# A change to a kernel

A Trainium2 kernel in raw Bass. Each change is traced through the code before it is run; then its result is given, and at the end why.

## The inputs

From the reference program:

~~~python
D_MODEL = 1024
BATCH = 1
SEQ = 1024
DEPTH = 1
MEM_LEN = 256
MLA_HEADS = 8
QK_NOPE_DIM = 64
QK_ROPE_DIM = 32
V_HEAD_DIM = 64
Q_LORA_RANK = 384
KV_LORA_RANK = 256
MLA_OUT = MLA_HEADS * V_HEAD_DIM
CONV_GROUPS = 8
CONV_DIM = 512
CONV_WIDTH = 3
GROUP_DIM = 64
MIX_WIDTH = MLA_OUT + CONV_DIM
IN_PROJ_COLS = Q_LORA_RANK + KV_LORA_RANK + QK_ROPE_DIM + 3 * CONV_DIM
ROPE_THETA = 10000.0
Q_BLOCK = 128
X_HEADS = 4
X_HEAD_DIM = D_MODEL // X_HEADS
PEER_HEADS = 8
PEER_KEYS = 128
PEER_EXPERTS = PEER_KEYS * PEER_KEYS
PEER_QDIM = 128
PEER_TOPK = 16
PEER_BLOCK = 128
EPS = 1e-6
kernel_name = 'hybrid_mla_shortconv_memxattn_peer'
_drawn_inputs = setup_inputs
def setup_inputs(seed: int = 0) -> dict:
    key = jax.random.key(seed)
    ks = iter(jax.random.split(key, 32))
    f32 = jnp.float32
    def nrm(shape, scale):
        return jax.random.normal(next(ks), shape, f32) * scale
    def gain(shape):
        return 1.0 + 0.02 * jax.random.normal(next(ks), shape, f32)
    L = DEPTH
    x = jax.random.normal(next(ks), (BATCH, SEQ, D_MODEL), f32)
    mem = jax.random.normal(next(ks), (BATCH, MEM_LEN, D_MODEL), f32)
    offs = jax.random.randint(next(ks), (BATCH, 1), 0, 1024, dtype=jnp.int32)
    positions = offs + jnp.arange(SEQ, dtype=jnp.int32)[None, :]
    return {
        'x': x,
        'mem': mem,
        'positions': positions,
        'g_mix': gain((L, D_MODEL)),
        'w_in': nrm((L, D_MODEL, IN_PROJ_COLS), D_MODEL ** -0.5),
        'g_q': gain((L, Q_LORA_RANK)),
        'w_uq': nrm((L, Q_LORA_RANK, MLA_HEADS * (QK_NOPE_DIM + QK_ROPE_DIM)), Q_LORA_RANK ** -0.5),
        'g_kv': gain((L, KV_LORA_RANK)),
        'w_ukv': nrm((L, KV_LORA_RANK, MLA_HEADS * (QK_NOPE_DIM + V_HEAD_DIM)), KV_LORA_RANK ** -0.5),
        'conv_w': nrm((L, CONV_WIDTH, CONV_DIM), CONV_WIDTH ** -0.5),
        'g_out': gain((L, MIX_WIDTH)),
        'w_o': nrm((L, MIX_WIDTH, D_MODEL), MIX_WIDTH ** -0.5),
        'g_x': gain((L, D_MODEL)),
        'g_mem': gain((L, D_MODEL)),
        'w_xq': nrm((L, D_MODEL, D_MODEL), D_MODEL ** -0.5),
        'w_xkv': nrm((L, D_MODEL, 2 * D_MODEL), D_MODEL ** -0.5),
        'w_xo': nrm((L, D_MODEL, D_MODEL), D_MODEL ** -0.5),
        'g_ffn': gain((L, D_MODEL)),
        'w_pq': nrm((L, D_MODEL, PEER_HEADS * PEER_QDIM), D_MODEL ** -0.5),
        'sub_keys': nrm((L, PEER_HEADS, 2, PEER_KEYS, PEER_QDIM // 2), (PEER_QDIM // 2) ** -0.5),
        'u_experts': nrm((L, PEER_EXPERTS, D_MODEL), D_MODEL ** -0.5),
        'v_experts': nrm((L, PEER_EXPERTS, D_MODEL), PEER_HEADS ** -0.5),
        'g_final': gain((D_MODEL,)),
    }
def setup_inputs(seed=0):
    import zlib
    import numpy as np
    out = dict(_drawn_inputs(seed))
    spreads = {}
    factors = {'g_q': 3.173, 'g_out': 2.716, 'g_x': 8.0, 'g_mem': 8.0, 'g_ffn': 22.886, 'g_final': 7.96}
    for name, (base, spread) in spreads.items():
        noise = np.random.default_rng([zlib.crc32(name.encode()), seed]).standard_normal(out[name].shape)
        drawn = base * np.exp(spread * noise) if base else spread * noise
        out[name] = __import__('jax').numpy.asarray(drawn.astype(out[name].dtype))
    for name, factor in factors.items():
        out[name] = (out[name] * factor).astype(out[name].dtype)
    return out
~~~

## The kernel

This version passes the check below. Parts that the changes do not touch are left out, as marked.

~~~python
import math
from contextlib import ExitStack
import concourse.bass as bass
from concourse import mybir
F32 = mybir.dt.float32
BF16 = mybir.dt.bfloat16
U32 = mybir.dt.uint32
I32 = mybir.dt.int32
ALU = mybir.AluOpType
ACT = mybir.ActivationFunctionType
AX_X = mybir.AxisListType.X
P = 128
SEQ = 1024
D = 1024
KT = D // P
BLOCKS = SEQ // P
MEM = 256
HEADS = 8
NOPE, ROPE, VDIM = 64, 32, 64
HALF = ROPE // 2
QK = NOPE + ROPE
QRANK, KVRANK = 384, 256
# ... lines 23 to 28 left out
PHEADS, PKEYS, PDIM = 8, 128, 64
TOPK = 16
EXPERTS = PHEADS * TOPK
# ... lines 32 to 37 left out
HALFC = 512
HB = 2
NG = BLOCKS // HB
GT = HB * P
# ... lines 42 to 47 left out
PAIRS = SEQ * TOPK * PHEADS // P // 2
BLOCK_PAIRS = EXPERTS // 2
# ... lines 50 to 53 left out
LEAD = 16
PARTS = [(0, 0, 1), (0, 1, 1), (0, 2, 2), (0, 4, 4)] + [(b, hd, HHALF) for b in range(1, BLOCKS) for hd in (0, HHALF)]
PART_AT = {(b * EXPERTS + hd * TOPK) // 2: n for n, (b, hd, _) in enumerate(PARTS)}
# ... lines 57 to 62 stand in the diff
G_COLS = 4 * KT + QT + KVT
# ... lines 64 to 76 left out
C_CQ, C_CKVR, C_CONV, C_UQ, C_UKV, C_HEAD, C_O, C_A, C_B, C_PQ, C_KEYS = 0, 2, 4, 10, 12, 13, 16, 20, 24, 28, 30
# ... lines 78 to 86 left out
    for kind, part in FOLDS:
# ... lines 88 to 128 left out
    for kind, part in FOLDS:
# ... lines 130 to 136 left out
        for stage in ("gc", "hx", "gb"):
# ... lines 138 to 140 left out
        for stage in ("wo", "ca", "cb"):
# ... lines 142 to 165 left out
def layer_kernel(nc, w, out):
    ctx = ExitStack()
    with ctx:
# ... lines 169 to 172 left out
        def sem(name):
            return ctx.enter_context(nc.semaphore(name))
# ... lines 175 to 189 left out
        cos_t = own("cos_t", [P, BLOCKS, HALF])
        sin_t = own("sin_t", [P, BLOCKS, HALF])
# ... lines 192 to 198 left out
        eps = own("eps", [P, 3])
        ss = own("ss", [P, 16])
        std = own("std", [P, 24])
# ... lines 202 to 212 left out
        grin = own("grin", [P, PHEADS])
# ... lines 214 to 217 left out
        dots = own("dots", [P, 4, 2])
        gelu = own("gelu", [P, 4, 2])
        weight = own("weight", [P, 4, 2])
        idx = own("idx", [P, 2, EXPERTS], U32)
        gate = own("gate", [P, 2, EXPERTS])
# ... lines 223 to 247 left out
        T = own("T", [P, KT, GT])
# ... lines 249 to 251 left out
        T2 = own("T2", [P, KT, GT])
# ... lines 253 to 256 left out
        qT = at("qT", s0, [QK, HEADS, GT])
# ... lines 258 to 277 left out
        ang = at("ang", r0 + 32, [P, 4, BLOCKS, HALF])
# ... lines 279 to 282 left out
        ps = ctx.enter_context(nc.psum_tensor("ps", [P, 8, HALFC], F32))
# ... lines 284 to 295 left out
        angle_set = sem("angle_set")
        sincos_set = sem("sincos_set")
# ... lines 298 to 323 left out
        hn_set = sem("hn_set")
# ... lines 325 to 334 stand in the diff
        mm_set = sem("mm_set")
# ... lines 336 to 369 left out
        def part_gates(part):
            b, hd, heads = PARTS[part]
            return gate[:, b % 2, hd * TOPK:(hd + heads) * TOPK]
        def own_rows(n):
            return n // ROWS_A_TURN * OWN + min(n % ROWS_A_TURN, OWN)
        def take(gen, n=1):
            for _ in range(n):
                if gen is not None:
                    next(gen, None)
# ... lines 379 to 506 left out
        def _(act):
            def root(dst, src, width, times=1.0, bias=0):
                return act.activation(dst, src, ACT.Sqrt, bias=eps[:, bias:bias + 1], scale=times / width)
            def load_h(b):
                act.wait_ge(h_parked, 16 * (b // HB + 1))
                if b >= 2:
# ... lines 513 to 528 stand in the diff
                        act.wait_ge(sums_out, b)
                        act.activation(junk[:], acc_v[:, (b - 1) % 2, :], ACT.Square, accum_out=fss[:, (b - 1) % 2:(b - 1) % 2 + 1])
                        act.drain()
                        root(fstd[:, (b - 1) % 2:(b - 1) % 2 + 1], fss[:, (b - 1) % 2:(b - 1) % 2 + 1], D).then_inc(froot_set, 1)
# ... lines 533 to 550 stand in the diff
                    if kind == "kv":
# ... lines 552 to 571 left out
            def enter(g):
# ... lines 573 to 577 left out
# ... lines 578 to 588 stand in the diff
                    for m in range(n):
# ... lines 590 to 609 stand in the diff
                for b in range(HB + 1):
# ... lines 611 to 623 stand in the diff
                                           scale=rinv[:, 4 + HB + b:5 + HB + b])
                            act.activation(vals_n[:, 4 * s:4 * s + 4, b, :], kv[:, :, NOPE:], ACT.Copy,
                                           scale=rinv[:, 4 + HB + b:5 + HB + b]).then_inc(act_out, 1)
# ... lines 627 to 639 stand in the diff
# ... lines 640 to 646 left out
                def turned(i, part):
# ... lines 648 to 654 left out
                    act.copy(probT[:, i % 2, first:first + m], ps[:, 4, 0:m]).then_inc(pt_set, 1)
                def heads_out(half):
                    act.wait_ge(weigh_set, g * HH + 8 * half + 8)
# ... lines 658 to 661 left out
# ... lines 662 to 668 stand in the diff
# ... lines 669 to 671 left out
                    if 3 <= i < HH + 3:
# ... lines 673 to 695 stand in the diff
                        ins = act.activation(xprobs[:, b, hd * MEM:(hd + 1) * MEM],
                                             bank(g, "ca", i)[:, hh * MEM:(hh + 1) * MEM], ACT.Exp,
# ... lines 698 to 739 stand in the diff
                act.activation(junk[:], memx[:, m, :], ACT.Square, accum_out=ss[:, 12 + m:13 + m])
# ... lines 741 to 746 stand in the diff
            for g in range(1, NG):
# ... lines 748 to 750 left out
        def _(pe):
# ... lines 752 to 756 left out
            def turn(part, stage, i, src, tiles=4, rows=P):
                dst = open_bank(part, stage, i)
                for k in range(tiles):
# ... lines 760 to 767 stand in the diff
# ... lines 768 to 771 left out
                        pe.wait_ge(diag_set, m + 1)
# ... lines 773 to 777 left out
            def spaced(work, units, steps):
                at_step = [(u + 1) * steps // units - 1 for u in range(units)]
                def step(n):
                    take(work, at_step.count(n))
                return step
            def project(g, stage, i, c, src, b, step):
                dst = open_bank(g, stage, i)
                for q in range(2):
                    chunk_in(pe, chunk_no(g, c + q))
                    for k in range(4):
                        mm = pe.matmul(dst, src[:, 4 * q + k, tokens(b)],
                                       chunk(chunk_no(g, c + q))[:, k * HALFC:(k + 1) * HALFC],
                                       start=(q == 0 and k == 0), stop=(q == 1 and k == 3))
                        if q == 1 and k == 3:
                            mm.then_inc(bank_set, 1)
                        step(4 * q + k)
            def features(g, stage, i, cols, step):
                dst = open_bank(g, stage, i)
                for m, (c, col, width) in enumerate(cols):
                    for q in range(2):
                        chunk_in(pe, chunk_no(g, c + q))
                        for k in range(4):
                            mm = pe.matmul(dst[:, m * GT:(m + 1) * GT],
                                           chunk(chunk_no(g, c + q))[:, k * width + col:k * width + col + P],
                                           T[:, 4 * q + k, :], start=(q == 0 and k == 0), stop=(q == 1 and k == 3))
                            if m == len(cols) - 1 and q == 1 and k == 3:
                                mm.then_inc(bank_set, 1)
                            step(8 * m + 4 * q + k)
# ... lines 806 to 808 left out
            def folds():
                for n, (kind, part) in enumerate(FOLDS):
# ... lines 811 to 828 left out
                    for q in range(2):
                        for k in range(4):
# ... lines 831 to 837 left out
                            else:
                                for dt in range(2):
                                    first = dt * D + q * HALFC
                                    mm = pe.matmul(dst, xvT[:, (2 * part + k // 2) * 2 + dt, k % 2 * P:(k % 2 + 1) * P],
                                                   chunks[k // 2][:, first:first + HALFC], start=(dt == 0), stop=(dt == 1))
# ... lines 843 to 856 stand in the diff
                        first = k % 4 * (KVRANK + ROPE) + KVRANK
                        mm = pe.matmul(dst[:, b * ROPE:(b + 1) * ROPE], T[:, k, tokens(b)],
# ... lines 859 to 867 stand in the diff
# ... lines 868 to 871 left out
                mm.then_inc(bank_set, 1)
                for stage, c in (("hx", C_CONV + 2), ("gb", C_CONV + 4)):
                    for i in range(2):
                        features(g, stage, i, [(c, (2 * i + m) * P, HALFC) for m in range(2)], spaced(work, ROOM[stage], 16))
                emptied(pe, g, "c", 2)
                for b in range(HB + 1):
                    if b < HB:
                        for s in range(2):
                            dst = open_bank(g, "q", 2 * b + s)
                            chunk_in(pe, chunk_no(g, C_UQ + s))
                            for k in range(QT):
                                mm = pe.matmul(dst[:, 0:QRANK], lat[:, k, tokens(b)],
# ... lines 884 to 890 stand in the diff
                            for k in range(KVT):
                                first = k * D + s * HALFC
                                mm = pe.matmul(dst, lat[:, QT + k, tokens(b)],
# ... lines 894 to 900 stand in the diff
                            .then_inc(bank_set, 1)
                    if b:
                        pe.wait_ge(qk_set, g * HB + b)
# ... lines 904 to 913 stand in the diff
# ... lines 914 to 952 left out
                for i in range(HH + 4):
                    if i < HH:
# ... lines 955 to 966 stand in the diff
                pe.wait_ge(yc_set, (g + 1) * 4)
# ... lines 968 to 991 stand in the diff
                    turn(g, "nT", i, lambda k: hn[:, bb % 3, (4 * (i % 2) + k) * P:(4 * (i % 2) + k + 1) * P])
                emptied(pe, g, "nT", 2 * HB - 1)
                keys = chunk(chunk_no(g, C_KEYS))
# ... lines 995 to 1001 stand in the diff
# ... lines 1002 to 1004 left out
                        for hd in range(4 * j, 4 * j + 4):
                            for c in range(2):
                                mm = pe.matmul(banks[c][:, hd % 4 * PKEYS:(hd % 4 + 1) * PKEYS],
                                               T2[c * PDIM:(c + 1) * PDIM, hd, tokens(b)],
# ... lines 1009 to 1015 stand in the diff
# ... lines 1016 to 1024 left out
        def _(dve):
# ... lines 1026 to 1114 left out
            def normalise_gates(part):
                heads = PARTS[part][2]
                g3 = part_gates(part).rearrange("p (h k) -> p h k", h=heads)
                dve.wait_ge(gate_exp, part + 1)
                dve.tensor_reduce(gsum[:, 0:heads], g3, AX_X, ALU.add)
# ... lines 1120 to 1127 stand in the diff
                dve.tensor_tensor(acc_v[:, b % 2, :], acc_v[:, b % 2, :], acc, ALU.add).then_inc(sums_out, 1)
# ... lines 1129 to 1137 left out
            def product(n):
                b, k = n // EXPERTS, n % EXPERTS
                dve.wait_ge(rows_in[n % RR], 16 * (n // RR + 1))
                dve.tensor_tensor_reduce(out=rows[n % RR][:, 0:D], in0=rows[n % RR][:, 0:D], in1=hn[:, b % 3, :], scale=1.0,
                                         scalar=0.0, op0=ALU.mult, op1=ALU.add,
                                         accum_out=dots[:, n // 2 % 4, n % 2:n % 2 + 1]).then_inc(dot_set, 1)
            def add_row(n):
# ... lines 1145 to 1151 stand in the diff
                                         scalar=weight[:, n // 2 % 4, n % 2:n % 2 + 1], in1=acc_v[:, b % 2, :],
                                         op0=ALU.mult, op1=ALU.add).then_inc(ax_set, 1)
# ... lines 1154 to 1159 left out
            def piece(upto):
# ... lines 1161 to 1177 stand in the diff
                    if p >= BLOCK_PAIRS and at_pair == 1:
# ... lines 1179 to 1194 stand in the diff
                    yield
# ... lines 1196 to 1206 left out
                dve.tensor_tensor(T[:, 4 * q:4 * q + 4, tokens(b)], bank(g, "xT", i).rearrange("p (k t) -> p k t", k=4),
                                  gains(G_MIX + 4 * q, 4), ALU.mult).then_inc(dve_out, 1)
            def folds():
                for n, (kind, part) in enumerate(FOLDS):
# ... lines 1211 to 1220 left out
                    for q in range(2):
# ... lines 1222 to 1224 left out
                        for k in (1, 3):
                            i = 8 * part + 4 * q + k
                            filled(dve, "m", kind, i)
                            if kind == "a":
                                dve.tensor_scalar(fold[q][:, k, :], bank("m", kind, i),
                                                  gcol[:, G_X + 4 * q + k:G_X + 4 * q + k + 1], None, ALU.mult).then_inc(dve_out, 1)
                            else:
                                dve.tensor_copy(fold[q][:, k, :], bank("m", kind, i)).then_inc(dve_out, 1)
            def add_to_h(g, stage, i):
                half, b = i // HB, i % HB
                filled(dve, g, stage, i)
                dve.tensor_tensor(h[:, b, half_cols(half)], h[:, b, half_cols(half)], bank(g, stage, i), ALU.add)\
# ... lines 1237 to 1255 stand in the diff
                                      bank(g, "hx", i).rearrange("p (m t) -> p m t", m=2), ALU.mult).then_inc(dve_out, 1)
# ... lines 1257 to 1266 left out
                    dve.drain()
# ... lines 1268 to 1274 stand in the diff
                def turned_pairs(b):
# ... lines 1276 to 1291 left out
                def group_roots(b):
# ... lines 1293 to 1296 left out
                    for m in range(2 * b, 2 * b + 2):
                        dve.scalar_tensor_tensor(out=T2[:, 4 + m, :], in0=T2[:, 4 + m, :],
                                                 scalar=gcol[:, G_OUT + 4 + m:G_OUT + 5 + m], in1=gsq[:, m, :],
# ... lines 1300 to 1309 stand in the diff
                def biggest(i):
                    n = key_blocks(g, i) * P
# ... lines 1312 to 1318 stand in the diff
                for b in range(HB):
                    dve.tensor_reduce(oss[:, b, :], osq[:, b, :].rearrange("p (h d) -> p h d", h=HEADS), AX_X, ALU.add)
                dve.tensor_tensor(ostd[:], rsum[:], rsum[:], ALU.mult)
# ... lines 1322 to 1328 stand in the diff
                for b in range(HB):
# ... lines 1330 to 1332 left out
                for b in range(HB):
                    filled(dve, g, "oT", b)
# ... lines 1335 to 1343 stand in the diff
                    emptied(dve, g, "ca", HB + b)
# ... lines 1345 to 1347 left out
                    dve.tensor_tensor(x4, x4, xrin[:, b, :].unsqueeze(2).to_broadcast([P, XHEADS, MEM]), ALU.mult)\
# ... lines 1349 to 1355 stand in the diff
                    dve.drain()
                    dve.tensor_scalar(xbias[:, b, 2 * half:2 * half + 2], xmx[:, b, 2 * half:2 * half + 2],
# ... lines 1358 to 1369 stand in the diff
                dve.wait_ge(gffn_in, 16 * (g + 1))
# ... lines 1371 to 1378 stand in the diff
            dve.wait_ge(consts_in, 16 * 3)
# ... lines 1380 to 1403 left out
            for i in range(4):
                m, q = i // 2, i % 2
                filled(dve, "m", "mT", i)
                dve.tensor_tensor(memT[:, 4 * q:4 * q + 4, m * P:(m + 1) * P], bank("m", "mT", i).rearrange("p (k t) -> p k t", k=4),
                                  gains(G_MEM + 4 * q, 4), ALU.mult).then_inc(dve_out, 1)
            scale_x(0)
            folds()
# ... lines 1411 to 1418 stand in the diff
# ... lines 1419 to 1428 left out
    gate_b, gate_c, hx = (w_in[:, at[i]:at[i + 1]] for i in (2, 3, 4))
# ... lines 1430 to 1457 left out
~~~

## The check

Each version is built for the chip and then run in the instruction-level simulator with its race detector on. The run must end, and the outputs must be finite and agree with the reference within bounds. A version can fail by a data race, a semaphore race, a deadlock, NaN or inf, wrong values, a read of memory that it has not written, or a refusal by the build. The simulator fills memory that was never written with NaN and refuses most reads of bytes that still belong to an earlier tile. The race detector takes semaphore waits and drains, with what follows from them, as order. Queue order serves between TensorE's matmuls and transposes, except in the row-tile case below; on another engine it does not order a compute instruction's write after an earlier compute instruction's read, whatever the distance. It also counts as data races, when nothing orders them, two engines on one PSUM bank and 32-partition quadrant, reads included; two matmuls from different row tiles of one tiling mode into one bank and quadrant; and two Pool instructions in which different Q7 cores both read or both write the same 16 partitions, the cores being counted from each operand's start partition. A wait on an engine's compute instruction covers its earlier compute instructions. Most reads of SBUF or PSUM bytes last written under another tensor's name are refused, padding included.

## Change 1, to the kernel above

~~~diff
--- before.py
+++ after.py
@@ -57,6 +57,8 @@
 PARTS_BEFORE = [sum(first < b for first, *_ in PARTS) for b in range(BLOCKS + 1)]
 ROOM = {"x": 3, "xT": 1, "c": 3, "kr": 1, "gc": 3, "hx": 3, "gb": 3, "q": 1, "kv": 1, "qT": 1, "head": 1, "oT": 1,
         "wo": 3, "hT": 2, "ca": 3, "pT": 2, "cb": 3, "nT": 2, "pq": 3, "ps": 1}
+FEWER = {"x": 3, "gc": 1, "hx": 1, "gb": 1, "wo": 1, "pT": 1, "nT": 2}
+ROOMS = [ROOM] + [dict((stage, n - (FEWER.get(stage, 0) if g == 1 else 0)) for stage, n in ROOM.items()) for g in range(1, NG)]
 POOL_CONSTS = 23
 LATENTS = [(0, 2), (2, 1), (3, 2)]
 G_MIX, G_Q, G_KV, G_OUT, G_X, G_MEM = 0, KT, KT + QT, KT + QT + KVT, 2 * KT + QT + KVT, 3 * KT + QT + KVT
@@ -325,10 +327,10 @@
         h_parked = sem("h_parked")
         gate_in = sem("gate_in")
         gate_exp = sem("gate_exp")
+        gate_set = sem("gate_set")
         idx_set = sem("idx_set")
         rows_in = [sem(f"rows_in{s}") for s in range(RR)]
         dot_set = sem("dot_set")
-        ge_set = sem("ge_set")
         av_set = sem("av_set")
         ax_set = sem("ax_set")
         diag_set = sem("diag_set")
@@ -513,16 +515,13 @@
                     act.wait_ge(out_stored[b % 2], 16 * (b // 2))
                 act.dma_start(acc_v[:, b % 2, :], h_park[b]).then_inc(h_in[b % 2], 16)
             def row_work():
-                for _ in range(LEAD - 1):
-                    yield
+                def exp_gates(part):
+                    act.wait_ge(gate_in, part + 1)
+                    act.activation(part_gates(part), part_gates(part), ACT.Exp).then_inc(gate_exp, 1)
                 load_h(0)
-                yield
+                exp_gates(0)
                 for p in range(PAIRS + 5):
                     b, at_pair = p // BLOCK_PAIRS, p % BLOCK_PAIRS
-                    if p in PART_AT:
-                        part = PART_AT[p]
-                        act.wait_ge(gate_in, part + 1)
-                        act.activation(part_gates(part), part_gates(part), ACT.Exp).then_inc(gate_exp, 1)
                     if at_pair == BLOCK_PAIRS - 8 and b + 1 < BLOCKS:
                         load_h(b + 1)
                     if at_pair == 2 and b:
@@ -533,18 +532,25 @@
                     if at_pair == 4 and b:
                         act.wait_ge(out_set, b)
                         act.dma_start(out[(b - 1) * P:b * P, :], acc_v[:, (b - 1) % 2, :]).then_inc(out_stored[(b - 1) % 2], 16)
-                    if 1 <= p <= PAIRS:
-                        act.wait_ge(av_set, p)
-                        for n in (2 * p - 2, 2 * p - 1):
+                    if p < PAIRS:
+                        for r in range(2):
+                            n, k = 2 * p + r, 2 * at_pair + r
+                            act.wait_ge(dot_set, n + 1)
+                            act.activation(gelu[:, p % 4, r:r + 1], dots[:, p % 4, r:r + 1], ACT.Gelu_apprx_tanh)
+                            if r == 0 and p in PART_AT:
+                                act.wait_ge(gate_set, PART_AT[p] + 1)
+                            act.drain()
+                            act.activation(weight[:, p % 4, r:r + 1], gelu[:, p % 4, r:r + 1], ACT.Copy,
+                                           scale=gate[:, b % 2, k:k + 1]).then_inc(av_set, 1)
                             if n % ROWS_A_TURN < OWN:
                                 m = own_rows(n)
                                 if m >= DIAGS:
                                     act.wait_ge(mm_set, m - DIAGS + 1)
+                                act.drain()
                                 act.activation(diag[:, m % DIAGS, :], ident[:], ACT.Copy,
-                                               scale=weight[:, (p - 1) % 4, n % 2:n % 2 + 1]).then_inc(diag_set, 1)
-                    if p < PAIRS:
-                        act.wait_ge(dot_set, 2 * p + 2)
-                        act.activation(gelu[:, p % 4, :], dots[:, p % 4, :], ACT.Gelu_apprx_tanh).then_inc(ge_set, 1)
+                                               scale=weight[:, p % 4, r:r + 1]).then_inc(diag_set, 1)
+                    if p + 1 in PART_AT:
+                        exp_gates(PART_AT[p + 1])
                     yield
             def folds():
                 for n, (kind, part) in enumerate(FOLDS):
@@ -578,11 +584,11 @@
                 root(std[:, 0:HB], ss[:, 0:HB], D).then_inc(root_set, 1)
             def front(g, work):
                 if g:
-                    take(work, ROOM["x"])
+                    take(work, ROOMS[g]["x"])
                     enter(g)
-                    take(work, 2 * HB * ROOM["xT"])
+                    take(work, 2 * HB * ROOMS[g]["xT"])
                 for i, (first, n) in enumerate(LATENTS):
-                    take(work, ROOM["c"])
+                    take(work, ROOMS[g]["c"])
                     filled(act, g, "c", i)
                     two = bank(g, "c", i)[:, 0:n * GT].rearrange("p (m t) -> p m t", m=n)
                     act.activation(sq[:, first:first + n, :], two, ACT.Square).then_inc(sq_set, 1)
@@ -590,20 +596,20 @@
                         ins = act.activation(lat[:, first + m, :], two[:, m, :], ACT.Copy,
                                              scale=gcol[:, G_Q + first + m:G_Q + first + m + 1])
                     ins.then_inc(act_out, 1)
-                take(work, ROOM["kr"])
+                take(work, ROOMS[g]["kr"])
                 filled(act, g, "kr", 0)
                 act.copy(krs[:].rearrange("p b r -> p (b r)"), bank(g, "kr", 0)[:, 0:HB * ROPE]).then_inc(act_out, 1)
                 for i in range(2):
-                    take(work, ROOM["gc"])
+                    take(work, ROOMS[g]["gc"])
                     filled(act, g, "gc", i)
                     act.copy(gcb[:, 2 * i:2 * i + 2, :].rearrange("p m t -> p (m t)"), bank(g, "gc", i)).then_inc(act_out, 1)
                 filled(act, g, "ss", 0)
                 both = bank(g, "ss", 0)
                 root(std[:, 4:4 + HB], both[:, 0:HB], QRANK, QK, 1)
                 root(std[:, 4 + HB:4 + 2 * HB], both[:, HB:2 * HB], KVRANK).then_inc(act_out, 1)
-                take(work, 2 * ROOM["hx"])
+                take(work, 2 * ROOMS[g]["hx"])
                 for i in range(2):
-                    take(work, ROOM["gb"])
+                    take(work, ROOMS[g]["gb"])
                     emptied(act, g, "gb", i)
                     act.activation(gsq[:, 2 * i:2 * i + 2, :], T2[:, 4 + 2 * i:6 + 2 * i, :], ACT.Square).then_inc(gsq_set, 1)
                 act.wait_ge(latr_set, g + 1)
@@ -611,13 +617,13 @@
                     if b < HB:
                         tile = qk[b % 2]
                         for s in range(2):
-                            take(work, ROOM["q"])
+                            take(work, ROOMS[g]["q"])
                             filled(act, g, "q", 2 * b + s)
                             act.activation(tile[:, 4 * s:4 * s + 4, :],
                                            bank(g, "q", 2 * b + s)[:, 0:QRANK].rearrange("p (h d) -> p h d", h=4),
                                            ACT.Copy, scale=rinv[:, 4 + b:5 + b]).then_inc(act_out, 1)
                         for s in range(2):
-                            take(work, ROOM["kv"])
+                            take(work, ROOMS[g]["kv"])
                             filled(act, g, "kv", 2 * b + s)
                             kv = bank(g, "kv", 2 * b + s).rearrange("p (h d) -> p h d", h=4)
                             act.activation(tile[:, HEADS + 4 * s:HEADS + 4 * s + 4, 0:NOPE], kv[:, :, 0:NOPE], ACT.Copy,
@@ -627,13 +633,13 @@
                         filled(act, g, "gss", b)
                         root(gsq[:, 2 * b:2 * b + 2, :].rearrange("p m t -> p (m t)"), bank(g, "gss", b), GDIM).then_inc(act_out, 1)
                     if b:
-                        take(work, ROOM["qT"])
+                        take(work, ROOMS[g]["qT"])
                         for s in range(2):
                             i = 2 * (b - 1) + s
                             filled(act, g, "qT", i)
                             act.copy(qT[:, 4 * s:4 * s + 4, tokens(b - 1)],
                                      bank(g, "qT", i)[0:QK, :].rearrange("p (h t) -> p h t", h=4)).then_inc(act_out, 1)
-                        take(work, ROOM["qT"])
+                        take(work, ROOMS[g]["qT"])
                         for s in range(2):
                             i = 2 * (b - 1) + s
                             filled(act, g, "kT", i)
@@ -662,7 +668,7 @@
                     act.activation(osq[:, :, cols].rearrange("p b (q d) -> p b q d", q=4), src, ACT.Square).then_inc(o_out, 1)
                 for i in range(HH + 5):
                     if i < HH + 4:
-                        take(work, ROOM["head"])
+                        take(work, ROOMS[g]["head"])
                     if i >= 12 and (i - 12) % 8 == 0:
                         heads_out((i - 12) // 8)
                     if 3 <= i < HH + 3:
@@ -673,23 +679,23 @@
                         turned(i - 3, 1)
                 act.wait_ge(oss_set, g + 1)
                 act.activation(orin[:], ostd[:], ACT.Sqrt, scale=1.0 / VDIM).then_inc(root_set, 1)
-                take(work, HB * ROOM["oT"])
+                take(work, HB * ROOMS[g]["oT"])
                 for i in range(2 * HB):
-                    take(work, ROOM["wo"])
+                    take(work, ROOMS[g]["wo"])
                     if i >= HB:
                         emptied(act, g, "wo", i)
                         act.drain()
                         act.activation(junk[:], h[:, i - HB, :], ACT.Square, accum_out=ss[:, 4 + i - HB:5 + i - HB])
                 act.drain()
                 root(std[:, 12:12 + HB], ss[:, 4:4 + HB], D, XDIM, 2).then_inc(root_set, 1)
-                take(work, ROOM["hT"])
+                take(work, ROOMS[g]["hT"])
                 for i in range(2 * HB):
                     filled(act, g, "hT", i)
                     act.copy(T[:, 4 * (i % 2):4 * (i % 2) + 4, tokens(i // 2)],
                              bank(g, "hT", i).rearrange("p (k t) -> p k t", k=4)).then_inc(act_out, 1)
                 for i in range(2 * HB):
                     half, b = i // HB, i % HB
-                    take(work, ROOM["ca"])
+                    take(work, ROOMS[g]["ca"])
                     act.wait_ge(xmax_set, g * 2 * HB + i + 1)
                     for hh in range(2):
                         hd = 2 * half + hh
@@ -698,42 +704,40 @@
                                              bias=xbias[:, b, hd:hd + 1], scale=rinv[:, 12 + b:13 + b],
                                              accum_out=xsum[:, b, hd:hd + 1])
                     ins.then_inc(act_out, 1)
-                take(work, ROOM["pT"])
+                take(work, ROOMS[g]["pT"])
                 for i in range(2 * HB):
                     filled(act, g, "pT", i)
                     act.copy(T2[:, 4 * (i % 2):4 * (i % 2) + 4, tokens(i // 2)],
                              bank(g, "pT", i).rearrange("p (k t) -> p k t", k=4)).then_inc(act_out, 1)
                 for i in range(2 * HB):
-                    take(work, ROOM["cb"])
+                    take(work, ROOMS[g]["cb"])
                     if i >= HB:
                         emptied(act, g, "cb", i)
                         act.drain()
                         act.activation(junk[:], h[:, i - HB, :], ACT.Square, accum_out=ss[:, 8 + i - HB:9 + i - HB])
                 act.drain()
                 root(std[:, 16:16 + HB], ss[:, 8:8 + HB], D).then_inc(root_set, 1)
-                take(work, ROOM["nT"])
+                take(work, ROOMS[g]["nT"])
                 for i in range(2 * HB):
                     filled(act, g, "nT", i)
                     act.copy(T[:, 4 * (i % 2):4 * (i % 2) + 4, tokens(i // 2)],
                              bank(g, "nT", i).rearrange("p (k t) -> p k t", k=4)).then_inc(act_out, 1)
                 for j in range(2):
                     for i in (2 * j, 2 * j + 1):
-                        take(work, ROOM["pq"])
+                        take(work, ROOMS[g]["pq"])
                         filled(act, g, "pq", i)
                         act.copy(T2[:, 2 * i:2 * i + 2, :].rearrange("p m t -> p (m t)"), bank(g, "pq", i)).then_inc(act_out, 1)
                     if g and j == 0:
                         act.wait_ge(idx_set, PARTS_BEFORE[g * HB])
                     for b in range(HB):
-                        take(work, ROOM["ps"])
+                        take(work, ROOMS[g]["ps"])
                         for c in range(2):
                             i = 4 * b + 2 * j + c
                             filled(act, g, "ps", i)
                             first = (c * PHEADS + j * 4) * PKEYS
                             act.copy(choice[:, b, first:first + HALFC], bank(g, "ps", i)).then_inc(act_out, 1)
             act.wait_ge(dve_set, 1)
-            act.wait_ge(angle_set, 1)
-            act.activation(sin_t[:], ang[:, 2], ACT.Sin)
-            act.activation(cos_t[:], ang[:, 3], ACT.Sin).then_inc(sincos_set, 1)
+            root(std[:, 22:23], eps[:, 0:1], D)
             act.wait_ge(mem_in, 16)
             for m in range(2):
                 act.drain()
@@ -741,6 +745,9 @@
             act.drain()
             root(std[:, 20:22], ss[:, 12:14], D).then_inc(root_set, 1)
             enter(0)
+            act.wait_ge(angle_set, 1)
+            act.activation(sin_t[:], ang[:, 2], ACT.Sin)
+            act.activation(cos_t[:], ang[:, 3], ACT.Sin).then_inc(sincos_set, 1)
             folds()
             work = row_work()
             front(0, None)
@@ -760,8 +767,6 @@
                     tr = pe.transpose(dst[0:rows, k * P:(k + 1) * P], src(k), ident[:])
                 tr.then_inc(bank_set, 1)
             def row_work():
-                for _ in range(LEAD):
-                    yield
                 for p in range(PAIRS + 1):
                     for n in (2 * p - 2, 2 * p - 1):
                         if n < 0 or n % ROWS_A_TURN >= OWN:
@@ -843,14 +848,14 @@
                             mm.then_inc(bank_set, 1)
             def front(g, work):
                 if g:
-                    take(work, ROOM["x"])
+                    take(work, ROOMS[g]["x"])
                     for i in range(2 * HB):
                         turn_x(g, i)
-                        take(work, ROOM["xT"])
+                        take(work, ROOMS[g]["xT"])
                 emptied(pe, g, "xT", 2 * HB - 1)
                 lats = [(C_CQ, m * P, QRANK) for m in range(QT)] + [(C_CKVR, m * P, KVRANK + ROPE) for m in range(KVT)]
                 for i, (first, n) in enumerate(LATENTS):
-                    features(g, "c", i, lats[first:first + n], spaced(work, ROOM["c"], 8 * n))
+                    features(g, "c", i, lats[first:first + n], spaced(work, ROOMS[g]["c"], 8 * n))
                 dst = open_bank(g, "kr", 0)
                 for b in range(HB):
                     for k in range(KT):
@@ -859,9 +864,9 @@
                                        chunk(chunk_no(g, C_CKVR + k // 4))[:, first:first + ROPE],
                                        start=(k == 0), stop=(k == KT - 1))
                 mm.then_inc(bank_set, 1)
-                take(work, ROOM["kr"])
+                take(work, ROOMS[g]["kr"])
                 for i in range(2):
-                    features(g, "gc", i, [(C_CONV, (2 * i + m) * P, HALFC) for m in range(2)], spaced(work, ROOM["gc"], 16))
+                    features(g, "gc", i, [(C_CONV, (2 * i + m) * P, HALFC) for m in range(2)], spaced(work, ROOMS[g]["gc"], 16))
                 dst = open_bank(g, "ss", 0)
                 pe.wait_ge(sq_set, (g + 1) * 3)
                 for b in range(HB):
@@ -884,7 +889,7 @@
                                                chunk(chunk_no(g, C_UQ + s))[:, k * QRANK:(k + 1) * QRANK],
                                                start=(k == 0), stop=(k == QT - 1))
                             mm.then_inc(bank_set, 1)
-                            take(work, ROOM["q"])
+                            take(work, ROOMS[g]["q"])
                         chunk_in(pe, chunk_no(g, C_UKV))
                         for s in range(2):
                             dst = open_bank(g, "kv", 2 * b + s)
@@ -894,7 +899,7 @@
                                                chunk(chunk_no(g, C_UKV))[:, first:first + HALFC],
                                                start=(k == 0), stop=(k == KVT - 1))
                             mm.then_inc(bank_set, 1)
-                            take(work, ROOM["kv"])
+                            take(work, ROOMS[g]["kv"])
                         dst = open_bank(g, "gss", b)
                         pe.wait_ge(gsq_set, g * 2 + b + 1)
                         pe.matmul(dst, bones[:], gsq[:, 2 * b:2 * b + 2, :].rearrange("p m t -> p (m t)"), start=True, stop=True)\
@@ -904,10 +909,10 @@
                         tile = qk[(b - 1) % 2]
                         for s in range(2):
                             turn(g, "qT", 2 * (b - 1) + s, lambda k: tile[:, 4 * s + k, :], rows=QK)
-                        take(work, ROOM["qT"])
+                        take(work, ROOMS[g]["qT"])
                         for s in range(2):
                             turn(g, "kT", 2 * (b - 1) + s, lambda k: tile[:, HEADS + 4 * s + k, :], rows=QK)
-                        take(work, ROOM["qT"])
+                        take(work, ROOMS[g]["qT"])
                 emptied(pe, g, "kT", 2 * HB - 1)
                 def score(i):
                     b, hd = i % HB, i // HB
@@ -955,12 +960,12 @@
                         score(i)
                     if 3 <= i < HH + 3:
                         turn_probs(i - 3, 0)
-                    take(work, ROOM["head"])
+                    take(work, ROOMS[g]["head"])
                     if i >= 4:
                         weigh(i - 4)
                     if 3 <= i < HH + 3:
                         turn_probs(i - 3, 1)
-                take(work, HB * ROOM["oT"])
+                take(work, HB * ROOMS[g]["oT"])
                 for b in range(HB):
                     pe.wait_ge(ot_set, g * HB + b + 1)
                     turn(g, "oT", b, lambda k: ot[:, b, k * P:(k + 1) * P])
@@ -968,24 +973,24 @@
                 for i in range(2 * HB):
                     half, b = i // HB, i % HB
                     emptied(pe, g, "oT", b)
-                    project(g, "wo", i, C_O + 2 * half, T2, b, spaced(work, ROOM["wo"], 8))
-                take(work, ROOM["hT"])
+                    project(g, "wo", i, C_O + 2 * half, T2, b, spaced(work, ROOMS[g]["wo"], 8))
+                take(work, ROOMS[g]["hT"])
                 for i in range(2 * HB):
                     emptied(pe, g, "wo", HB + i // 2)
                     turn(g, "hT", i, lambda k: h[:, i // 2, (4 * (i % 2) + k) * P:(4 * (i % 2) + k + 1) * P])
                 for i in range(2 * HB):
                     half, b = i // HB, i % HB
                     emptied(pe, g, "hT", 2 * b + 1)
-                    project(g, "ca", i, C_A + 2 * half, T, b, spaced(work, ROOM["ca"], 8))
-                take(work, ROOM["pT"])
+                    project(g, "ca", i, C_A + 2 * half, T, b, spaced(work, ROOMS[g]["ca"], 8))
+                take(work, ROOMS[g]["pT"])
                 for i in range(2 * HB):
                     pe.wait_ge(xprob_set, g * HB + i // 2 + 1)
                     turn(g, "pT", i, lambda k: xprobs[:, i // 2, (4 * (i % 2) + k) * P:(4 * (i % 2) + k + 1) * P])
                 for i in range(2 * HB):
                     half, b = i // HB, i % HB
                     emptied(pe, g, "pT", 2 * b + 1)
-                    project(g, "cb", i, C_B + 2 * half, T2, b, spaced(work, ROOM["cb"], 8))
-                take(work, ROOM["nT"])
+                    project(g, "cb", i, C_B + 2 * half, T2, b, spaced(work, ROOMS[g]["cb"], 8))
+                take(work, ROOMS[g]["nT"])
                 for i in range(2 * HB):
                     bb = g * HB + i // 2
                     pe.wait_ge(hn_set, bb + 1)
@@ -995,7 +1000,7 @@
                 for j in range(2):
                     for i in (2 * j, 2 * j + 1):
                         features(g, "pq", i, [(C_PQ + 3 * j, (2 * i + m) % 4 * P, HALFC) for m in range(2)],
-                                 spaced(work, ROOM["pq"], 16))
+                                 spaced(work, ROOMS[g]["pq"], 16))
                     if j == 0:
                         chunk_in(pe, chunk_no(g, C_KEYS))
                     for b in range(HB):
@@ -1009,7 +1014,7 @@
                                                keys[c * PDIM:(c + 1) * PDIM, hd * PKEYS:(hd + 1) * PKEYS], start=True, stop=True)
                                 if hd % 4 == 3:
                                     mm.then_inc(bank_set, 1)
-                        take(work, ROOM["ps"])
+                        take(work, ROOMS[g]["ps"])
             pe.wait_ge(pool_set, POOL_CONSTS)
             for i in range(4):
                 pe.wait_ge(scaled_set, i // 2 + 1)
@@ -1120,8 +1125,7 @@
                 dve.drain()
                 dve.reciprocal(grin[:, 0:heads], gsum[:, 0:heads])
                 dve.drain()
-                dve.tensor_tensor(g3, g3, grin[:, 0:heads].unsqueeze(2).to_broadcast([P, heads, TOPK]), ALU.mult)
-                dve.drain()
+                dve.tensor_tensor(g3, g3, grin[:, 0:heads].unsqueeze(2).to_broadcast([P, heads, TOPK]), ALU.mult).then_inc(gate_set, 1)
             def add_sums(b):
                 dve.wait_ge(mm_set, own_rows((b + 1) * EXPERTS))
                 dve.wait_ge(ax_set, (b + 1) * EXPERTS // ROWS_A_TURN)
@@ -1145,7 +1149,7 @@
                 b = n // EXPERTS
                 if n % EXPERTS == ROWS_A_TURN - 1:
                     dve.wait_ge(h_in[b % 2], 16 * (b // 2 + 1))
-                dve.wait_ge(av_set, n // 2 + 1)
+                dve.wait_ge(av_set, n + 1)
                 if n >= ROWS_A_TURN:
                     dve.wait_ge(ax_set, n // ROWS_A_TURN)
                 dve.scalar_tensor_tensor(out=acc_v[:, b % 2, :], in0=rows[n % RR][:, D:2 * D],
@@ -1161,17 +1165,15 @@
                 if parts_done[0] < upto and next(chosen, None) == "part":
                     parts_done[0] += 1
             def row_work():
-                for p in range(-LEAD, PAIRS + 5):
+                for p in range(PAIRS + 5):
                     b, at_pair = p // BLOCK_PAIRS, p % BLOCK_PAIRS
-                    if p < 0:
-                        piece(2)
-                    elif p < 28:
+                    if p < 28:
                         piece(3 if p < 12 else 4)
                     elif at_pair < 28 and at_pair % 2:
                         piece(PARTS_BEFORE[b] + 2)
-                    if 0 <= b and b + 1 < BLOCKS and (b + 1) % HB and 30 <= at_pair < 58 and at_pair % 2 == 0:
+                    if b + 1 < BLOCKS and (b + 1) % HB and 30 <= at_pair < 58 and at_pair % 2 == 0:
                         piece(PARTS_BEFORE[b + 1] + 1)
-                    if 0 <= b and b + 1 < BLOCKS and (b + 1) % HB == 0 and at_pair >= BLOCK_PAIRS - LEAD:
+                    if b + 1 < BLOCKS and (b + 1) % HB == 0 and at_pair >= BLOCK_PAIRS - LEAD:
                         piece(PARTS_BEFORE[b + 1] + 1)
                     if p + 2 in PART_AT:
                         assert parts_done[0] > PART_AT[p + 2]
@@ -1179,16 +1181,10 @@
                         add_sums(b - 1)
                     if p >= BLOCK_PAIRS and at_pair == 3:
                         finish(b - 1)
-                    if 0 <= p < PAIRS:
+                    if p < PAIRS:
                         product(2 * p)
-                    if 1 <= p <= PAIRS:
-                        if p - 1 in PART_AT:
-                            normalise_gates(PART_AT[p - 1])
-                        dve.wait_ge(ge_set, p)
-                        bb, k = (2 * p - 2) // EXPERTS, (2 * p - 2) % EXPERTS
-                        dve.tensor_tensor(weight[:, (p - 1) % 4, :], gelu[:, (p - 1) % 4, :], gate[:, bb % 2, k:k + 2],
-                                          ALU.mult).then_inc(av_set, 1)
-                    if 0 <= p < PAIRS:
+                        if p in PART_AT:
+                            normalise_gates(PART_AT[p])
                         product(2 * p + 1)
                     if 1 <= p <= PAIRS and (2 * p - 1) % ROWS_A_TURN >= OWN:
                         add_row(2 * p - 1)
@@ -1237,19 +1233,19 @@
                     .then_inc(dve_out, 1)
             def front(g, work):
                 if g:
-                    take(work, ROOM["x"])
+                    take(work, ROOMS[g]["x"])
                     scale_x(g)
                     for i in range(2 * HB):
-                        take(work, ROOM["xT"])
+                        take(work, ROOMS[g]["xT"])
                         turned_x(g, i)
-                take(work, 3 * ROOM["c"])
-                take(work, ROOM["kr"])
-                take(work, 2 * ROOM["gc"])
+                take(work, 3 * ROOMS[g]["c"])
+                take(work, ROOMS[g]["kr"])
+                take(work, 2 * ROOMS[g]["gc"])
                 emptied(dve, g, "ss", 0)
                 dve.reciprocal(rinv[:, 4:4 + 2 * HB], std[:, 4:4 + 2 * HB]).then_inc(latr_set, 1)
                 dve.tensor_copy(z[:, :, 0:2], zt[:])
                 for i in range(2):
-                    take(work, ROOM["hx"])
+                    take(work, ROOMS[g]["hx"])
                     filled(dve, g, "hx", i)
                     emptied(dve, g, "gc", i)
                     dve.tensor_tensor(z[:, 2 * i:2 * i + 2, 2:], gcb[:, 2 * i:2 * i + 2, :],
@@ -1268,7 +1264,7 @@
                 dve.tensor_copy(zt[:], z[:, :, GT:])
                 dve.drain()
                 for i in range(2):
-                    take(work, ROOM["gb"])
+                    take(work, ROOMS[g]["gb"])
                     filled(dve, g, "gb", i)
                     dve.tensor_tensor(T2[:, 4 + 2 * i:6 + 2 * i, :], T2[:, 4 + 2 * i:6 + 2 * i, :],
                                       bank(g, "gb", i).rearrange("p (m t) -> p m t", m=2), ALU.mult).then_inc(dve_out, 1)
@@ -1300,10 +1296,10 @@
                                                  op0=ALU.mult, op1=ALU.mult).then_inc(yc_set, 1)
                 for b in range(HB + 1):
                     if b < HB:
-                        take(work, 2 * ROOM["q"] + 2 * ROOM["kv"])
+                        take(work, 2 * ROOMS[g]["q"] + 2 * ROOMS[g]["kv"])
                         turned_pairs(b)
                     if b:
-                        take(work, 2 * ROOM["qT"])
+                        take(work, 2 * ROOMS[g]["qT"])
                         if b == HB:
                             for bb in range(HB):
                                 group_roots(bb)
@@ -1312,7 +1308,7 @@
                     dve.wait_ge(score_set, g * HH + i + 1)
                     dve.tensor_reduce(nmx[:, i % 4:i % 4 + 1], head_scores(i, n), AX_X, ALU.max, negate=True).then_inc(max_set, 1)
                 for i in range(HH + 4):
-                    take(work, ROOM["head"])
+                    take(work, ROOMS[g]["head"])
                     if i < HH:
                         biggest(i)
                 dve.wait_ge(o_out, 2 * g + 2)
@@ -1322,7 +1318,7 @@
                 dve.drain()
                 dve.scalar_tensor_tensor(out=ostd[:], in0=ostd[:], scalar=VDIM * EPS, in1=oss[:], op0=ALU.mult, op1=ALU.add)\
                     .then_inc(oss_set, 1)
-                take(work, HB * ROOM["oT"])
+                take(work, HB * ROOMS[g]["oT"])
                 dve.wait_ge(root_set, 1 + g * 4 + 2)
                 dve.reciprocal(orin[:], orin[:])
                 dve.drain()
@@ -1335,9 +1331,9 @@
                     dve.tensor_tensor(T2[:, 0:4, tokens(b)], bank(g, "oT", b).rearrange("p (k t) -> p k t", k=4),
                                       gains(G_OUT, 4), ALU.mult).then_inc(dve_out, 1)
                 for i in range(2 * HB):
-                    take(work, ROOM["wo"])
+                    take(work, ROOMS[g]["wo"])
                     add_to_h(g, "wo", i)
-                take(work, ROOM["hT"])
+                take(work, ROOMS[g]["hT"])
                 dve.wait_ge(root_set, 1 + g * 4 + 3)
                 dve.reciprocal(rinv[:, 12:12 + HB], std[:, 12:12 + HB])
                 def spread(b):
@@ -1349,7 +1345,7 @@
                         .then_inc(xprob_set, 1)
                 for i in range(2 * HB):
                     half, b = i // HB, i % HB
-                    take(work, ROOM["ca"])
+                    take(work, ROOMS[g]["ca"])
                     filled(dve, g, "ca", i)
                     dve.tensor_reduce(xmx[:, b, 2 * half:2 * half + 2], bank(g, "ca", i).rearrange("p (h m) -> p h m", h=2),
                                       AX_X, ALU.max, negate=True)
@@ -1358,12 +1354,12 @@
                                       rinv[:, 12 + b:13 + b], None, ALU.mult).then_inc(xmax_set, 1)
                     if i > HB:
                         spread(i - HB - 1)
-                take(work, ROOM["pT"])
+                take(work, ROOMS[g]["pT"])
                 spread(HB - 1)
                 for i in range(2 * HB):
-                    take(work, ROOM["cb"])
+                    take(work, ROOMS[g]["cb"])
                     add_to_h(g, "cb", i)
-                take(work, ROOM["nT"])
+                take(work, ROOMS[g]["nT"])
                 dve.wait_ge(root_set, 1 + g * 4 + 4)
                 dve.reciprocal(rinv[:, 16:16 + HB], std[:, 16:16 + HB])
                 dve.drain()
@@ -1371,8 +1367,8 @@
                 for b in range(HB):
                     dve.scalar_tensor_tensor(out=hn[:, (g * HB + b) % 3, :], in0=h[:, b, :], scalar=rinv[:, 16 + b:17 + b],
                                              in1=g_ffn[:], op0=ALU.mult, op1=ALU.mult).then_inc(hn_set, 1)
-                take(work, 4 * ROOM["pq"])
-                take(work, 2 * HB * ROOM["ps"])
+                take(work, 4 * ROOMS[g]["pq"])
+                take(work, 2 * HB * ROOMS[g]["ps"])
             dve.memset(eps[:, 0:1], EPS)
             dve.memset(eps[:, 1:2], QK * EPS)
             dve.memset(eps[:, 2:3], XDIM * EPS).then_inc(dve_set, 1)
@@ -1411,8 +1407,8 @@
             dve.wait_ge(sincos_set, 1)
             work = row_work()
             front(0, None)
-            while parts_done[0] < 1:
-                piece(1)
+            while parts_done[0] < 2:
+                piece(2)
             for g in range(1, NG):
                 front(g, work)
             rest_of(work)
~~~

### Trace

1. Hunks in order.
   - Header: `FEWER` and `ROOMS` are added, with smaller room counts for g == 1.
   - Semaphores: `gate_set` added, `ge_set` removed.
   - ACT `row_work`: the lead yields go. `exp_gates` moves ahead of use. Gelu, `weight` and `diag` are made per row; `av_set` now counts rows.
   - ACT `front`: every `ROOM[...]` take becomes `ROOMS[g][...]`.
   - ACT prologue: `root(std[:, 22:23], ...)` is added and the two Sin activations move after `enter(0)`.
   - PE `row_work`: the `LEAD` yields go.
   - PE `front`: takes for x, xT, c, kr, gc, q, kv, qT, head, oT, wo, hT, ca, pT, cb, nT, pq and ps move to `ROOMS[g]`.
   - DVE `normalise_gates`: `gate_set` replaces the last drain.
   - DVE `add_row`: the wait becomes `av_set >= n + 1`.
   - DVE `row_work`: negative trips go, the weight product goes, normalising moves one trip earlier, still between the two products.
   - DVE `front`: takes move to `ROOMS[g]`. Before `front(1)`, two parts are chosen.

2. Part choosing. `PART_AT` is {0:0, 8:1, 16:2, 32:3, 64:4, ...}, taking `HHALF` as 4. Is `assert parts_done[0] > PART_AT[p + 2]` still met? At p=6 part 1 needs `parts_done` ≥ 2, which `while parts_done[0] < 2` gives. At p=14 part 2 needs 3: `piece(3)` runs for p=0..11 and `piece(4)` for p=12..14. The former 16 lead trips only called `piece(2)`, so part 2 has the same 15 calls as before. Closed by the while line.

3. Gate handshake. ACT runs `exp_gates(0)` in its first take, waiting `gate_in >= 1`, and increments `gate_exp`. DVE at p=0 runs `product(0)`, then `normalise_gates(0)` waits `gate_exp >= 1` and increments `gate_set`. ACT p=0 r=0 waits `dot_set >= 1`, does gelu, waits `gate_set >= 1`, drains, and reads `gate`. At p=8 `exp_gates(1)` was issued at the end of trip 7, so DVE's normalise between rows 16 and 17 finds it. No cycle. `weight` is written after the drain that covers gelu, and `diag` reads it after another drain. In-place reuse of `gate[:, b % 2]` two blocks later follows `add_sums`, which waits on `mm_set` and `ax_set` for the whole block. `gsum` and `grin` reuse is separated by the drains inside `normalise_gates`.

4. `dots` reuse: does DVE overwrite `dots[:, p % 4]` at p+4 before ACT's gelu read it? The DVE waits that could order this are `add_row`'s `av_set >= n + 1`, whose spacing is `ROWS_A_TURN`, and `rows_in`, which depends on the gather side. `ROWS_A_TURN`, `RR` and the gather loop are left out, so this is undecided.

5. Prologue. `std` has 24 columns, so column 22 exists; `eps[:, 0:1]` is written before `dve_set` and ACT waits `dve_set >= 1`. DVE waits `sincos_set` only just before `front(0)`, after its own `folds()`, and ACT issues the Sins before its `folds()`. No cycle is visible. Who else uses the bytes of `ang` is left out.

6. Room accounting for g=1. The reduction is x 3, gc 2·1, hx 2·1, gb 2·1, wo 4·1, pT 1, nT 2: 16 in all, equal to `LEAD`. The g=1 values are x 0, xT 1, c 3, kr 1, gc 2, hx 2, gb 2. All three engines need the same counts at the same stage. Do they?
   - ACT: 0 + 4 (xT) + 9 (c) + 1 (kr) + 4 (gc) = 18, then `take(work, 2 * ROOMS[g]["hx"])` gives 22, then gb 0 gives 24.
   - DVE: 18 after gc, 20 before `filled(dve, g, "hx", 0)`, 22 before hx 1, 24 before `filled(dve, g, "gb", 0)`.
   - PE: 18 after gc. The next printed lines are `for stage, c in (("hx", C_CONV + 2), ("gb", C_CONV + 4)):` and `features(g, stage, i, ..., spaced(work, ROOM[stage], 16))`. They lie between the hunks starting at 859 and 884, so they are unchanged and still read `ROOM[stage]`, which is 3.
   PE therefore takes 21 and 24 by the ends of hx 0 and hx 1, and goes on to 27 and 30 for gb.

7. What a PE trip needs. Trip p handles rows 2p-2 and 2p-1 and waits `diag_set, m + 1` for owned ones. C trips on PE thus need C-1 trips on ACT, and ACT trip p waits `dot_set >= 2p + 2` at its second row, so it needs DVE trip p as well. `spaced(work, 3, 16)` takes at steps 4, 9 and 15. The last matmul's `bank_set` increment is issued before `step(15)`, so two takes precede each stage's increment.

8. Does the lead already block at hx?
   - hx 0: PE has 20 trips before the increment and needs 19 on ACT. DVE has 20 and ACT may run to 24. It proceeds.
   - hx 1: PE has 21 + 2 = 23 trips before the increment and needs 22 on ACT, hence 22 on DVE. DVE reaches 22 before waiting on hx 1. It just proceeds.

9. gb 0: PE starts at 24 trips and takes two more before the increment, 26 in all. The 26th is trip p=25, rows 48 and 49.
   - PE waits for the `diag` of row 48 if it is owned.
   - ACT has made 24 trips (p=0..23, rows to 47) and stands at `emptied(act, g, "gb", 0)`, which waits for DVE's product on gb 0.
   - DVE has made 24 trips and stands at `filled(dve, g, "gb", 0)`, which waits for the PE increment issued before `step(15)`.
   `product(48)` is never issued, `dot_set` stays at 48, and ACT never makes the diagonal for row 48.

10. Is row 48 owned by PE, with `ROWS_A_TURN` and `OWN` left out? `add_row(2 * p - 1)` is printed for odd rows. `add_row` starts a block at `n % EXPERTS == ROWS_A_TURN - 1` and waits `ax_set, n // ROWS_A_TURN`: one DVE row per turn, the last. `add_sums` waits `ax_set` for `(b + 1) * EXPERTS // ROWS_A_TURN`, one for each turn, with EXPERTS = 128. That fits an even turn with `OWN = ROWS_A_TURN - 1`. Even rows then always fall below `OWN`, so row 48 belongs to PE, and the printed `pe.wait_ge(diag_set, m + 1)` applies.

11. Could the machine escape? The Trainium skill says matmuls start and complete in program order, and that ACT and DVE queues are strict FIFO, so neither the later gb matmuls nor the rows behind ACT's and DVE's waits can go ahead. In the earlier code ACT and PE both took 3 per stage: PE stood one trip short of ACT's count before each increment, so there was no such wait.

12. Weighing. The cycle PE (diag of row 48) → ACT (`emptied` gb 0) → DVE (`filled` gb 0) → PE is certain on every schedule at g=1. A race on `dots` is only possible and rests on omitted constants. The forecast is that the run stops in the second group's gb stage, with the three engines waiting on each other.

Verdict before the run: it deadlocks (chance of passing: 4 in 100).

### Result

The version deadlocked.

~~~text
DeadlockException: Deadlock detected!
simulate(): machine quiescent with 47 timeline(s) still parked — deadlock:
  core 0 I-13788: parked on SemWait { wait: SyncWait { sync_type: semaphore, id: 166, ant_name: Some("diag_set"), wait_mode: sem_ge_imm, wait_value: Some(37), wait_reg: None }, receive_overhead_ns: 29 }
  core 0 I-19540: parked on SemWait { wait: SyncWait { sync_type: semaphore, id: 116, ant_name: Some("bank_set"), wait_mode: sem_ge_imm, wait_value: Some(129), wait_reg: None }, receive_overhead_ns: 7 }
[cut]
~~~

## Trying a fix

Steps 6 to 10 found it. `diag_set` >= 37 is PE's wait for m = 36, which is row 48 if likely `ROWS_A_TURN` is 4 and `OWN` 3. The faulty take is PE's unchanged `spaced(work, ROOM[stage], 16)`. The `bank_set` 129 waiter is unnamed; the list is cut.

~~~diff
--- before.py
+++ after.py
@@ -878,5 +878,5 @@
                 for stage, c in (("hx", C_CONV + 2), ("gb", C_CONV + 4)):
                     for i in range(2):
-                        features(g, stage, i, [(c, (2 * i + m) * P, HALFC) for m in range(2)], spaced(work, ROOM[stage], 16))
+                        features(g, stage, i, [(c, (2 * i + m) * P, HALFC) for m in range(2)], spaced(work, ROOMS[g][stage], 16))
                 emptied(pe, g, "c", 2)
                 for b in range(HB + 1):
~~~

PE now takes 2 trips in each hx and gb stage of g = 1 and stands at 23 before gb 0's increment, against 24 on ACT and DVE. All three leave gb at 26, and no other printed take still reads `ROOM`. The deadlock may have hidden a race on `dots` or on the bytes of `ang`, or an unequal take in a left-out line; these weigh less. Chance of passing: 85 in 100.

The patched version failed with a data race.

~~~text
RaceCondition: Single-core race (core 0)
WRITE(junk_87) without proper synchronization with prior op WRITE(junk_87) which is Activation instruction #597, but this WRITE is only synchronized with Activation instructions through #596.
Prior Instruction I-6053 : ACT Activation out=[dt.bfloat16@junk_87_set:[[1024, 128], [1, 1024]], dt.float32@ss_63_set+4:[[16, 128], [1, 1]]] in=[dt.float32@h_110_set:[[2048, 128], [1, 1024]], 0, 1, 0] func=ActivationFunctionType.Square 
Current Instruction I-6055 : ACT Activation wait:S[sums_out]>=1 out=[dt.bfloat16@junk_87_set:[[1024, 128], [1, 1024]], dt.float32@fss_77_set:[[2, 128], [1, 1]]] in=[dt.float32@acc_v_89_set:[[2048, 128], [1, 1024]], 0, 1, 0] func=ActivationFunctionType.Square 
~~~

### A second try, on top of the first

The first cause holds: the deadlock is gone, and a race it hid shows. I-6053, #597, squares `h` into `junk` and `ss` column 4: `front`'s wo square at i = 2. I-6055 is `row_work`'s square into `junk`; its `sums_out` >= 1 makes it trip 66, `at_pair` 2 of block 1. With `HH` 16, ACT has taken 26 trips after gb, 38 after qT, 58 after the heads, 60 after oT and 66 by wo i = 2; the take at i = 3 starts with trip 66, and no drain stands between. Formerly, 15 lead yields and the take for `load_h(0)` put trip 66 in take 83, before that square. Removing the ACT lead, with the smaller counts, moved it. The other printed squares into `junk` follow a drain; this one needs its own, which serves every block.

~~~diff
--- before.py
+++ after.py
@@ -527,4 +527,5 @@
                     if at_pair == 2 and b:
                         act.wait_ge(sums_out, b)
+                        act.drain()
                         act.activation(junk[:], acc_v[:, (b - 1) % 2, :], ACT.Square, accum_out=fss[:, (b - 1) % 2:(b - 1) % 2 + 1])
                         act.drain()
~~~

The drain completes the wo square before the row square writes `junk`, and the drain already after the row square orders it before `front`'s later ones. It waits only for ACT instructions already issued, so it adds no cycle between engines. The run stopped at its first race, so a later one, on gates, on `dots` or in left-out lines, may still follow; the printed waits on `av_set`, `dot_set` and `mm_set` make that less likely. Chance of passing: 82 in 100.

The patched version passed the check.

The run confirms both repairs together; the patched version was not run on a chip, and the hx part of the new count was not tested alone. The second try's "before that square" is false: formerly take 83 fell in the two hT takes, after both wo squares and the drain before their root. `HH` 16 is inferred, since its line is left out; it fits the trip. No printed line reads `junk`, so on the printed lines no result hangs on which square lands there last. The drain gives the two writes the order that the check asks for.

## Why change 1 failed

The deadlock's deciding rule is code arithmetic: each engine's cumulative takes before an increment must not need a trip that another engine makes only after that increment. Before the change all three engines read one table, `ROOM`, so their counts agreed at each stage.

The second fault is a write after a write on ACT. The check takes only semaphore waits and drains as order there, so two activations that write `junk` need one of them between, and the wait on `sums_out` says nothing of `front`'s square.

What protected it was placement. Formerly ACT stood at 69 takes after oT and at 81 by wo i = 3, so take 83, trip 66, came in `take(work, ROOM["hT"])`. The `act.drain()` between the wo loop and its root already lay between. The change moved the trip to the first take at i = 3, between the squares.

The Trainium skill gives ACT and DVE strict FIFO queues and in-order matmuls, so a chip would hang on the deadlock too (not run).

The trace in hindsight. Steps 6 and 9 decided the deadlock: counts 24, 24 and 26 recompute, and the wait at 37 fits row 48. Step 11 is false in "PE stood one trip short of ACT's count before each increment": ACT takes both hx rooms at once, so before the hx 0 increment PE was 2 trips on against ACT's 6, four short. One short holds for hx 1 and gb 0. Step 10 inferred left-out constants; 37 supports 4 and 3. Step 4 left `dots` open. The patched version keeps that reuse and ran without a race, so the doubt is settled for the checker. The trace did not ask which activations the moved trips now fall between, so it missed the race on `junk` that the deadlock hid.

To carry over. When the interleaving counts of one stage become per group, find every engine's take of that stage, including calls outside the diff that look the count up through a loop variable such as `ROOM[stage]`, and compare cumulative trips before each increment. Then recount where each moved trip lands, and check that a drain or a wait still separates its writes from its new neighbours' writes to shared scratch such as `junk`.
